# A change to a kernel

A Trainium2 kernel in Tile. Each change is traced through the code before it is run; then its result is given, and at the end why.

## The inputs

From the reference program:

~~~python
D_MODEL = 1024
BATCH = 1
SEQ = 512
DEPTH = 1
CHUNK = 64
Q_BLOCK = 128
HEAD_DIM = 64
N_HEADS_SB = 8
N_HEADS_FOX = 8
D_SB = N_HEADS_SB * HEAD_DIM
D_FOX = N_HEADS_FOX * HEAD_DIM
N_BRANCH = 2
IN_SIZES = (D_SB, D_SB, D_SB, D_SB,
            D_FOX, D_FOX, D_FOX, D_FOX,
            N_HEADS_FOX,
            N_BRANCH * D_MODEL)
D_IN = sum(IN_SIZES)
EPS = 1e-6
NEG_BIG = -1e30
N_MEM = 256
MIX_WIDTH = D_MODEL
DA_WIDTH = MIX_WIDTH // 2
CV_WIDTH = MIX_WIDTH - DA_WIDTH
DA_HEADS = 4
DA_VDIM = DA_WIDTH // DA_HEADS
DA_QKDIM = DA_VDIM // 2
ROT_DIM = DA_QKDIM // 4
ROPE_THETA = 500000.0
CV_KERNEL = 31
X_HEADS = 4
X_HEAD_DIM = D_MODEL // X_HEADS
D_FF = 2816
FFN_KERNEL = 3
Q_COLS = DA_HEADS * 2 * DA_QKDIM
K_COLS = DA_HEADS * 2 * DA_QKDIM
V_COLS = DA_HEADS * DA_VDIM
CV_COLS = 2 * CV_WIDTH
IN_COLS = Q_COLS + K_COLS + V_COLS + CV_COLS
_drawn_inputs = setup_inputs
def setup_inputs(seed=0):
    out = dict(first_inputs(seed))
    for name, value in second_inputs(seed + 1).items():
        if name != "x":
            out[name + "_2"] = value
    return out
def setup_inputs(seed=0):
    import zlib
    import numpy as np
    out = dict(_drawn_inputs(seed))
    spreads = {}
    factors = {'norm_g': 5.564,
     'b_gate': 8.0,
     'norm_mix_g_2': 3.1,
     'lam_q1_2': 8.0,
     'lam_k1_2': 2.839,
     'subln_g_2': 5.929,
     'cv_dw_b_2': 3.525,
     'cv_ln_g_2': 6.006,
     'cv_ln_b_2': 6.723,
     'norm_cross_g_2': 8.0,
     'norm_mem_g_2': 8.0,
     'norm_ffn_g_2': 3.988,
     'norm_final_g_2': 2.855}
    for name, (base, spread) in spreads.items():
        noise = np.random.default_rng([zlib.crc32(name.encode()), seed]).standard_normal(out[name].shape)
        drawn = base * np.exp(spread * noise) if base else spread * noise
        out[name] = __import__('jax').numpy.asarray(drawn.astype(out[name].dtype))
    for name, factor in factors.items():
        out[name] = (out[name] * factor).astype(out[name].dtype)
    return out
~~~

## The kernel

This version passes the check below. Parts that the changes do not touch are left out, as marked.

~~~python
from contextlib import ExitStack
import concourse.bass as bass
import concourse.tile as tile
from concourse import mybir
from concourse._compat import with_exitstack
F32 = mybir.dt.float32
F32R = mybir.dt.float32r
BF16 = mybir.dt.bfloat16
I32 = mybir.dt.int32
AF = mybir.ActivationFunctionType
ALU = mybir.AluOpType
AX = mybir.AxisListType
PSUM = bass.MemoryType.PSUM
DRAM = bass.MemoryType.DRAM
P = 128
T = 512
NT = 4
D = 1024
KD = 8
NM = 256
NF = 22
EPS = 1e-6
NEG = -1e30
LAM_INIT = 0.2
PI = 3.1415925
C2PI = (6.28125, 0.0019350051879882812, 3.019813448190689e-07)
UNITS = {}
N_UNITS = 0
def _add(name, n):
    global N_UNITS
    UNITS[name] = N_UNITS
    N_UNITS += n
for _name, _n in (
    ("mk", 8), ("mv", 8), ("ada", 24), ("va", 4), ("za", 4), ("zb", 4), ("qa", 4), ("ka", 4),
    ("wf", 1), ("vb", 4), ("qb", 4), ("kb", 4), ("g", 16), ("osb", 4), ("ofox", 4), ("wout", 8),
    ("u2", 8), ("v2", 4), ("q2", 4), ("k2", 4), ("wo2a", 4), ("wo2c", 4), ("cq", 8), ("co", 8),
    ("up", 44), ("down", 24),
):
    _add(_name, _n)
VEC = {}
N_VEC = 0
def _vadd(name, n):
    global N_VEC
    VEC[name] = (N_VEC, n)
    N_VEC += n
for _name, _n in (
    ("c", 8), ("b_shift", 8), ("b_scale", 8), ("b_mgate", 8), ("norm_g", 8), ("b_gate", 16),
    ("final_g", 8), ("g_mix", 8), ("g_cross", 8), ("g_mem", 8), ("g_ffn", 8), ("g_final", 8),
    ("subln", 1), ("cv_b", 4), ("ln_g", 4), ("ln_b", 4), ("cv_w", 4 * 31), ("ffn_w", 44 * 3),
    ("b_forget", 1), ("m_hi", 1), ("m_lo", 1),
):
    _vadd(_name, _n)
CST = {"ident": (0, 128), "freq": (128, 8), "msb": (136, 128), "mfox": (264, 128), "sel": (392, 256)}
N_CST = 648
START_LO = "P"
B1_LO = "DP"
B2_LO = "P"
DENSE_LO = "DP"
FFN_LO = "DP"
CONV_POOL = 7
@with_exitstack
def block_kernel(ctx, tc, wts, vec, lam_v, cst, x_t, mem_t, pos, out):
    nc = tc.nc
    pe, act, dve, pool = nc.tensor, nc.scalar, nc.vector, nc.gpsimd
    def f32(ap):
        return ap.bitcast(F32)
    const = ctx.enter_context(tc.tile_pool(name="const", bufs=1))
    wrp = ctx.enter_context(tc.tile_pool(name="wr", bufs=3))
    whp = ctx.enter_context(tc.tile_pool(name="wh", bufs=3))
    wlp = ctx.enter_context(tc.tile_pool(name="wl", bufs=3))
    hp = ctx.enter_context(tc.tile_pool(name="h", bufs=24))
    smp = ctx.enter_context(tc.tile_pool(name="small", bufs=2))
    dramp = ctx.enter_context(tc.tile_pool(name="dram", bufs=1, space=DRAM))
    ps = ctx.enter_context(tc.tile_pool(name="ps", bufs=1, space=PSUM))
    def ps_lin(n=T):
        return ps.tile([P, n], F32, tag="lin", bufs=3, name="lin")
    def ps_z():
        return ps.tile([P, T], F32, tag="z", bufs=3, name="z")
    def ps_pv():
        return ps.tile([P, T], F32, tag="pv", bufs=1, name="pv")
    def ps_sm():
        return ps.tile([P, T], F32, tag="sm", bufs=1, name="sm")
    def htile(dt=F32R):
        return hp.tile([P, T], dt, tag="h", name="h")
    def mm(o, lhsT, rhs, start, stop):
        pe.matmul(o, lhsT=lhsT, rhs=rhs, start=start, stop=stop, skip_group_check=True)
    def load(i, n=D):
        raw = wrp.tile([P, D], F32, tag="wr", name="wr")
        nc.sync.dma_start(out=raw[:, :n], in_=wts[i, :, :n])
        return raw
    lo_on = {"D": dve, "P": pool}
    lo_seq = ["D", 0]
    def lo_engine():
        lo_seq[1] += 1
        return lo_on[lo_seq[0][lo_seq[1] % len(lo_seq[0])]]
    def split(raw, n=D):
        hi = whp.tile([P, D], F32R, tag="wh", name="wh")
        lo = wlp.tile([P, D], F32R, tag="wl", name="wl")
        act.copy(out=hi[:, :n], in_=raw[:, :n])
        lo_engine().tensor_tensor(out=lo[:, :n], in0=raw[:, :n], in1=f32(hi[:, :n]), op=ALU.subtract)
        return hi, lo
    def unit(name, j, n=D):
        return split(load(UNITS[name] + j, n), n)
    def mm3(o, wh, wl, xh, xl, start, stop):
        mm(o, wh, xh, start, False)
        mm(o, wh, xl, False, False)
        mm(o, wl, xh, False, stop)
    def lin_k(o, w, off, xs, start=True, stop=True):
        wh, wl = w
        n = len(xs)
        for j, (xh, xl) in enumerate(xs):
            c = slice(off + j * P, off + (j + 1) * P)
            mm3(o, wh[:, c], wl[:, c], xh, xl, start and j == 0, stop and j == n - 1)
    def chunk(name, c, xs):
        o = ps_lin()
        lin_k(o, unit(name, c), 0, xs)
        return o
    def tok(name, xs, half):
        banks = [ps_lin(), ps_lin()]
        for kk in range(2):
            wh, wl = unit(name, 2 * half + kk)
            for j in range(4):
                k = 4 * kk + j
                xh, xl = xs[k]
                c = slice(j * 256, (j + 1) * 256)
                for i in range(NT):
                    o = banks[i // 2][:, (i % 2) * 256:(i % 2) * 256 + 256]
                    t = slice(i * P, (i + 1) * P)
                    mm(o, xh[:, t], wh[:, c], k == 0 and i % 2 == 0, False)
                    mm(o, xh[:, t], wl[:, c], False, False)
                    mm(o, xl[:, t], wh[:, c], False, k == 7)
        return banks
    def split_sb(src, hi=None, lo=None):
        hi = htile() if hi is None else hi
        lo = htile() if lo is None else lo
        act.copy(out=hi, in_=src)
        dve.tensor_tensor(out=lo, in0=src, in1=f32(hi), op=ALU.subtract)
        return hi, lo
    def scaled_split(src, g):
        hi, lo = htile(), htile()
        act.activation(out=hi, in_=src, func=AF.Identity, scale=g)
        dve.scalar_tensor_tensor(out=lo, in0=src, scalar=g, in1=f32(hi), op0=ALU.mult, op1=ALU.subtract)
        return hi, lo
    vecs = const.tile([P, N_VEC], F32, name="vecs")
    idf = const.tile([P, P + 8], F32, name="idf")
    start = ExitStack()
    st = start.enter_context(tc.tile_pool(name="start", bufs=1))
    memt = st.tile([P, KD, NM], F32, name="memt")
    xt0 = st.tile([P, KD, T], F32, name="xt0")
    csts = st.tile([P, N_CST], F32, name="csts")
# ... lines 151 to 155 left out
    def V(name, j=0, n=1):
        o = VEC[name][0] + j
        return vecs[:, o:o + n]
    def C(name):
        o, n = CST[name]
        return csts[:, o:o + n]
    ones = const.tile([P, P], F32, name="ones")
    dve.memset(ones, 1.0)
    ident = idf[:, :P]
    freq = idf[:, P:]
    identb = const.tile([P, P], BF16, name="identb")
    msb = const.tile([P, P], BF16, name="msb")
    mfox = const.tile([P, P], BF16, name="mfox")
    def col_sums(accs):
        o = ps_sm()
        for a, acc in enumerate(accs):
            for i in range(NT):
                pe.matmul(o[:, a * NT + i:a * NT + i + 1], lhsT=acc[:, i * P:(i + 1) * P],
                          rhs=ones[:, 0:1], start=True, stop=True)
        return o[:, :len(accs) * NT]
    def rsq_v(o, v):
        w = o.shape[1]
        y, t, g = (smp.tile([P, 16], F32, tag="rq" + n, name="rq")[:, :w] for n in "ytg")
        dve.tensor_scalar(out=y.bitcast(I32), in0=v.bitcast(I32), scalar1=1, scalar2=None,
                          op0=ALU.arith_shift_right)
        dve.tensor_scalar(out=y.bitcast(I32), in0=y.bitcast(I32), scalar1=-1, scalar2=0x5F3759DF,
                          op0=ALU.mult, op1=ALU.add)
        dve.tensor_scalar(out=g, in0=v, scalar1=-0.5, scalar2=None, op0=ALU.mult)
        for n in range(3):
            dve.tensor_tensor(out=t, in0=y, in1=y, op=ALU.mult)
            dve.tensor_tensor(out=t, in0=t, in1=g, op=ALU.mult)
            dve.scalar_tensor_tensor(out=o if n == 2 else y, in0=t, scalar=1.5, in1=y, op0=ALU.add, op1=ALU.mult)
    def rsq(o, src, n):
        v = smp.tile([P, 16], F32, tag="rv", name="rv")[:, :o.shape[1]]
        dve.tensor_scalar(out=v, in0=src, scalar1=1.0 / n, scalar2=EPS, op0=ALU.mult, op1=ALU.add)
        rsq_v(o, v)
    def bcast(col, o, nt=NT):
        dg = smp.tile([P, NT, P], F32, tag="dg", bufs=1, name="dg")
        for i in range(nt):
            dve.tensor_scalar(out=dg[:, i], in0=ident, scalar1=col[:, i:i + 1], scalar2=None, op0=ALU.mult)
        b = ps_sm()
        pe.matmul(b[:, :nt * P], lhsT=ones, rhs=dg[:, :nt].rearrange("p a b -> p (a b)"), start=True, stop=True)
        act.copy(out=o, in_=b[:, :nt * P])
    def add_squares(acc, src, first, scale=1.0):
        if first:
            act.activation(out=acc, in_=src, func=AF.Square, scale=scale)
        else:
            q = smp.tile([P, T], F32, tag="sq", name="sq")
            act.activation(out=q, in_=src, func=AF.Square, scale=scale)
            pool.tensor_tensor(out=acc, in0=acc, in1=q, op=ALU.add)
    msum = ps_sm()
    for k in range(KD):
        q = st.tile([P, NM], F32, tag="msq", bufs=2, name="msq")
        act.activation(out=q, in_=memt[:, k], func=AF.Square)
        for i in range(2):
            mm(msum[:, i:i + 1], q[:, i * P:(i + 1) * P], ones[:, 0:1], k == 0 and i == 0, k == KD - 1)
    mrc = st.tile([P, 2], F32, name="mrc")
    rsq(mrc, msum[:, :2], D)
    mrb = st.tile([P, NM], F32, name="mrb")
    bcast(mrc, mrb, 2)
    mh = st.tile([P, KD, NM], F32R, name="mh")
    ml = st.tile([P, KD, NM], F32R, name="ml")
    for k in range(KD):
        g = V("g_mem", k)
        act.activation(out=mh[:, k], in_=memt[:, k], func=AF.Identity, scale=g)
        dve.scalar_tensor_tensor(out=ml[:, k], in0=memt[:, k], scalar=g, in1=f32(mh[:, k]),
                                 op0=ALU.mult, op1=ALU.subtract)
    acc3 = st.tile([P, 3, D], F32, name="acc3")
    def ada_k(part, k):
        raw = st.tile([P, D], F32, tag="ar", bufs=3, name="ar")
        nc.sync.dma_start(out=raw, in_=wts[UNITS["ada"] + part * KD + k])
        if k == 0:
            dve.tensor_scalar(out=acc3[:, part], in0=raw, scalar1=V("c", 0), scalar2=None, op0=ALU.mult)
        else:
            dve.scalar_tensor_tensor(out=acc3[:, part], in0=raw, scalar=V("c", k), in1=acc3[:, part],
                                     op0=ALU.mult, op1=ALU.add)
    def ada_end(part):
        o = ps_sm()
        for j in range(KD):
            pe.matmul(o[:, j:j + 1], lhsT=acc3[:, part, j * P:(j + 1) * P], rhs=ones[:, 0:1], start=True, stop=True)
        return o[:, :KD]
    shift = const.tile([P, KD], F32, name="shift")
    gain = const.tile([P, KD], F32, name="gain")
    mgate = const.tile([P, KD], F32, name="mgate")
    kv_d = dramp.tile([4, P, D], F32, name="kv_d")
    ma_d = dramp.tile([KD, P, T], F32, name="ma_d")
    kts = st.tile([P, KD, NM], F32, name="kts")
    vts = st.tile([P, 2, D], F32, name="vts")
    ms = [(mh[:, k], ml[:, k]) for k in range(KD)]
    def mem_k(c):
        o = ps_lin()
        lin_k(o[:, :NM], unit("mk", c), 0, ms)
        dve.tensor_tensor(out=kts[:, c], in0=o[:, :NM], in1=mrb, op=ALU.mult)
    def mem_v(h):
        o = ps_lin()
        for kk in range(2):
            wh, wl = unit("mv", 2 * h + kk)
            for j in range(4):
                k = 4 * kk + j
                c = slice(j * 256, (j + 1) * 256)
                for i in range(2):
                    oo = o[:, i * 256:(i + 1) * 256]
                    t = slice(i * P, (i + 1) * P)
                    mm(oo, mh[:, k, t], wh[:, c], k == 0 and i == 0, False)
                    mm(oo, mh[:, k, t], wl[:, c], False, False)
                    mm(oo, ml[:, k, t], wh[:, c], False, k == 7)
# ... lines 262 to 265 left out
    xacc = st.tile([P, T], F32, name="xacc")
    xrc = st.tile([P, NT], F32, name="xrc")
    xrb = st.tile([P, T], F32, name="xrb")
    def x_in():
        for k in range(0, KD, 2):
            nc.sync.dma_start(out=xt0[:, k:k + 2], in_=x_t[k * P:(k + 2) * P].rearrange("(k p) t -> p k t", p=P))
        nc.sync.dma_start(out=csts, in_=cst)
        for k in range(KD):
            add_squares(xacc, xt0[:, k], k == 0)
        rsq(xrc, col_sums([xacc]), D)
        bcast(xrc, xrb)
        for k in range(KD):
            pool.tensor_tensor(out=xt0[:, k], in0=xt0[:, k], in1=xrb, op=ALU.mult)
# ... lines 279 to 293 left out
    for k in range(KD):
        xk = xt0[:, k]
        dve.tensor_scalar(out=xk, in0=xk, scalar1=gain[:, k:k + 1], scalar2=shift[:, k:k + 1],
                          op0=ALU.mult, op1=ALU.add)
        hs.append(split_sb(xk))
    dve.tensor_copy(out=identb, in_=ident)
    dve.tensor_copy(out=msb, in_=C("msb"))
    dve.tensor_copy(out=mfox, in_=C("mfox"))
    for i in range(2):
        nc.sync.dma_start(out=kv_d[i], in_=kts[:, 4 * i:4 * i + 4].rearrange("p a b -> p (a b)"))
# ... lines 304 to 307 left out
    dve.tensor_tensor(out=mgate, in0=o, in1=V("b_mgate", 0, KD), op=ALU.add)
    lamv = st.tile([P, 256], F32, name="lamv")
    nc.sync.dma_start(out=lamv, in_=lam_v)
    lamt = st.tile([P, 2, 64], F32, name="lamt")
    lams = st.tile([P, 2], F32, name="lams")
    lv = lamv.rearrange("p (a b d) -> p a b d", a=2, b=2)
    dve.tensor_tensor(out=lamt, in0=lv[:, :, 0], in1=lv[:, :, 1], op=ALU.mult)
    dve.tensor_reduce(out=lams, in_=lamt, axis=AX.X, op=ALU.add)
    act.activation(out=lams, in_=lams, func=AF.Exp)
    lam = const.tile([P, 1], F32, name="lam")
    dve.tensor_tensor(out=lam, in0=lams[:, 0:1], in1=lams[:, 1:2], op=ALU.subtract)
    dve.tensor_scalar(out=lam, in0=lam, scalar1=LAM_INIT, scalar2=None, op0=ALU.add)
    start.close()
    ROWS = (((0, 0),), ((1, 0), (3, 384)), ((2, 0),))
    BW = (512, 512, 256)
    COLS = (((3, 0),), ((2, 0), (0, 384)), ((1, 0),))
    def qk_tiles(ap, n=10):
        return [ap.tile([P, T], F32R, tag="qk", bufs=n, name="qk") for _ in range(5)]
    E, O = slice(0, 64), slice(64, 128)
    def q_stack(o, scale, qe, qo):
        act.activation(out=qe[E], in_=o[E], func=AF.Copy, scale=scale)
        act.activation(out=qo[O], in_=o[O], func=AF.Copy, scale=scale)
        dve.scalar_tensor_tensor(out=qe[O], in0=o[E], scalar=scale, in1=f32(qe[E]), op0=ALU.mult, op1=ALU.subtract)
        dve.scalar_tensor_tensor(out=qo[E], in0=o[O], scalar=scale, in1=f32(qo[O]), op0=ALU.mult, op1=ALU.subtract)
    def k_stack(o, ke, ko, kl):
        act.copy(out=ke[E], in_=o[E])
        act.copy(out=ko[O], in_=o[O])
        nc.sync.dma_start(out=f32(ke[O]), in_=f32(ke[E]))
        nc.sync.dma_start(out=f32(ko[E]), in_=f32(ko[O]))
        dve.tensor_tensor(out=kl[E], in0=o[E], in1=f32(ke[E]), op=ALU.subtract)
        dve.tensor_tensor(out=kl[O], in0=o[O], in1=f32(ko[O]), op=ALU.subtract)
    def row_scores(zz, i, odd, qkt, mask, first, extra=None):
        qe, qo, ke, ko, kl = qkt
        q, k, r = (qo, ko, O) if odd else (qe, ke, E)
        t = slice(i * P, (i + 1) * P)
        mm(zz, q[:, t], k[:, i * P:], first, False)
        mm(zz, q[r, t], kl[r, i * P:], False, False)
        if extra is not None:
            sel, f = extra
            mm(zz, sel, f[:, i * P:], False, False)
        mm(zz[:, :P], identb, mask, False, True)
    def transposed(pt, ap):
        out_ = {}
        where = {i: (b, o) for b, parts in enumerate(ROWS) for i, o in parts}
        for b, parts in enumerate(COLS):
            z = ps_z()
            for c, o in parts:
                for i in range(c + 1):
                    rb_, ro = where[i]
                    ro += (c - i) * P
                    pe.transpose(z[:, o + i * P:o + (i + 1) * P], pt[rb_][:, ro:ro + P], ident)
            hi = ap.tile([P, BW[b]], F32R, tag=f"th{b}", bufs=1, name="th")
            lo = ap.tile([P, BW[b]], F32R, tag=f"tl{b}", bufs=1, name="tl")
            split_sb(z[:, :BW[b]], hi, lo)
            for c, o in parts:
                w = (c + 1) * P
                out_[c] = (hi[:, o:o + w], lo[:, o:o + w])
        return out_
    def p_tiles(ap):
        return [ap.tile([P, BW[b]], F32, tag=f"p{b}", bufs=2, name="p") for b in range(3)]
    b1 = ExitStack()
    b1p = b1.enter_context(tc.tile_pool(name="b1", bufs=1))
    gp = b1.enter_context(tc.tile_pool(name="gp", bufs=1))
    selr = gp.tile([P, 2, P], F32R, name="selr")
    sels = gp.tile([P, 2, P], F32, name="sels")
    nc.sync.dma_start(out=sels.rearrange("p a b -> p (a b)"), in_=cst[:, CST["sel"][0]:])
    pool.tensor_scalar(out=selr, in0=sels, scalar1=1.0, scalar2=None, op0=ALU.mult)
    at_st = ExitStack()
    ap = at_st.enter_context(tc.tile_pool(name="att", bufs=1))
    def values(name):
        v = ap.tile([P, NT, 4, 4, 64], F32R, tag="v", name="v")
        for half in range(2):
            for tp, o in enumerate(tok(name, hs, half)):
                for a in range(2):
                    i = 2 * tp + a
                    src = o[:, a * 256:(a + 1) * 256].rearrange("p (j e d) -> p j e d", j=2, e=2)
                    vi = v[:, i, 2 * half:2 * half + 2]
                    act.copy(out=vi[:, :, 0:4:3], in_=src)
                    dve.tensor_tensor(out=vi[:, :, 1:3], in0=src, in1=f32(vi[:, :, 0:4:3]), op=ALU.subtract)
        return v
    def silu(name, c):
        o = chunk(name, c, hs)
        t = ap.tile([P, T], F32, tag="zs", bufs=4, name="zs")
        act.activation(out=t, in_=o, func=AF.Sigmoid)
        dve.tensor_tensor(out=t, in0=o, in1=t, op=ALU.mult)
        return t
    def qk(qn, kn, c):
        qe, qo, ke, ko, kl = qkt = qk_tiles(ap)
        q_stack(chunk(qn, c, hs), 0.125, qe, qo)
        k_stack(chunk(kn, c, hs), ke, ko, kl)
        return qkt
    def head_out(v, p, odd, tt, zs):
        pv = ps_pv()
        for c in (3, 2, 1, 0):
            w = (c + 1) * P
            vs = v[:, c, p, 2 * odd:2 * odd + 2].rearrange("p a d -> p (a d)")
            mm(pv[:, :w], vs, tt[c][0], c == 3, False)
            mm(pv[:, :w], vs, tt[c][1], False, c == 0)
        r, x = (O, E) if odd else (E, O)
        y = ap.tile([P, T], F32, tag="y", bufs=2, name="y")
        act.copy(out=y[r], in_=pv[x])
        dve.tensor_tensor(out=y[r], in0=pv[r], in1=y[r], op=ALU.add)
        pool.tensor_tensor(out=zs[r], in0=zs[r], in1=y[r], op=ALU.mult)
    def stick_head(qkt, v, p, odd, zs):
        pt = p_tiles(ap)
        for b, parts in enumerate(ROWS):
            z = ps_z()
            w = BW[b]
            for i, o in parts:
                row_scores(z[:, o:o + T - i * P], i, odd, qkt, msb, o == 0)
            om = ap.tile([P, T], F32, tag="om", bufs=2, name="om")
            act.activation(out=om[:, :w], in_=z[:, :w], func=AF.Sigmoid, scale=-1.0)
            act.activation(out=pt[b], in_=z[:, :w], func=AF.Sigmoid)
            for i, o in parts:
                e = o + T - i * P - 1
                dve.tensor_tensor_scan(out=om[:, o:e], data0=om[:, o:e], data1=om[:, o:e], initial=1.0,
                                       op0=ALU.mult, op1=ALU.bypass)
                (dve if b == 0 else pool).tensor_tensor(out=pt[b][:, o + 1:e + 1], in0=pt[b][:, o + 1:e + 1],
                                                        in1=om[:, o:e], op=ALU.mult)
        head_out(v, p, odd, transposed(pt, ap), zs)
    lo_seq[0] = B1_LO
    ya = []
# ... lines 430 to 434 left out
        zs = silu("za", p)
# ... lines 436 to 443 left out
    ft = gp.tile([P, T], F32, tag="f", bufs=3, name="ft")
    fm = gp.tile([P, T], F32, tag="f", bufs=3, name="fm")
    nF = gp.tile([P, T], F32R, name="nF")
# ... lines 447 to 454 left out
    fh = gp.tile([P, T], F32R, tag="f", bufs=3, name="fh")
# ... lines 456 to 459 left out
    def gate_chunk(c):
        o = chunk("g", c, hs)
        t = gp.tile([P, T], F32, tag="gt", bufs=8, name="gt")
        act.activation(out=t, in_=o, func=AF.Sigmoid, bias=V("b_gate", c))
        return t
    g0 = []
    def first_branch(j):
        w = unit("osb", j)
        for b in range(2):
            o = ps_lin()
            lin_k(o, w, b * 512, ya)
            c = 2 * j + b
            dve.tensor_tensor(out=g0[c], in0=o, in1=g0[c], op=ALU.mult)
            nc.sync.dma_start(out=ma_d[c], in_=g0[c])
    def fox_head(qkt, v, p, odd, zs):
        pt = p_tiles(ap)
        q32 = slice(32 * p, 32 * p + 32)
        for b, parts in enumerate(ROWS):
# ... lines 478 to 481 left out
            for i, o in parts:
                zz = z[:, o:o + T - i * P]
                pp = pt[b][:, o:o + T - i * P]
                nm = smp.tile([P, 1], F32, tag="nm", bufs=4, name="nm")
                dve.reduce_max(out=nm, in_=zz, axis=AX.X, negate=True)
                sm = smp.tile([P, 1], F32, tag="smc", bufs=4, name="smc")
# ... lines 488 to 508 left out
    xr_st = ctx.enter_context(tc.tile_pool(name="xres", bufs=1, side="right"))
    xr = xr_st.tile([P, KD, T], F32, name="xr")
# ... lines 511 to 514 left out
    for j in range(4):
        w = unit("ofox", j)
        for b in range(2):
# ... lines 518 to 520 left out
            ma = gp.tile([P, T], F32, tag="f", bufs=3, name="ma")
            nc.sync.dma_start(out=ma, in_=ma_d[c])
            dve.tensor_tensor(out=g1[c], in0=o, in1=g1[c], op=ALU.mult)
            dve.tensor_tensor(out=g1[c], in0=g1[c], in1=ma, op=ALU.add)
            merged.append(split_sb(g1[c]))
    gfm = const.tile([P, KD], F32, name="gfm")
    dve.tensor_tensor(out=gfm, in0=V("final_g", 0, KD), in1=V("g_mix", 0, KD), op=ALU.mult)
    nacc = xr_st.tile([P, 2, T], F32, name="nacc")
    us = []
    for c in range(KD):
        o = chunk("wout", c, merged)
        xc = xr[:, c]
        dve.scalar_tensor_tensor(out=xc, in0=o, scalar=mgate[:, c:c + 1], in1=xc, op0=ALU.mult, op1=ALU.add)
        us.append(scaled_split(xc, gfm[:, c:c + 1]))
        add_squares(nacc[:, 0], xc, c == 0)
        add_squares(nacc[:, 1], xc, c == 0, scale=V("final_g", c))
    b1.close()
    r1c = const.tile([P, NT], F32, name="r1c")
    r12c = const.tile([P, NT], F32, name="r12c")
    rb = xr_st.tile([P, 2, T], F32, name="rb")
    cs = col_sums([nacc[:, 0], nacc[:, 1]])
    t4 = const.tile([P, NT], F32, name="t4")
    t5 = const.tile([P, NT], F32, name="t5")
    dve.tensor_scalar(out=t4, in0=cs[:, 0:NT], scalar1=1.0 / D, scalar2=EPS, op0=ALU.mult, op1=ALU.add)
    dve.tensor_scalar(out=t5, in0=cs[:, NT:2 * NT], scalar1=1.0 / D, scalar2=None, op0=ALU.mult)
    dve.scalar_tensor_tensor(out=t5, in0=t4, scalar=EPS, in1=t5, op0=ALU.mult, op1=ALU.add)
    rsq_v(r12c, t5)
    bcast(r12c, rb[:, 0])
    rsq_v(r1c, t4)
    bcast(r1c, rb[:, 1])
    for c in range(KD):
        dve.scalar_tensor_tensor(out=xr[:, c], in0=xr[:, c], scalar=V("final_g", c), in1=rb[:, 1],
                                 op0=ALU.mult, op1=ALU.mult)
    b2 = ExitStack()
    b2p = b2.enter_context(tc.tile_pool(name="b2", bufs=1))
    lo_seq[0] = B2_LO
    PADW = T + 30
    cps = []
    for c in range(4):
        cp = b2p.tile([P, PADW], F32, tag="cp", bufs=5, name="cp")
        pool.memset(cp[:, T:], 0.0)
        oa = chunk("u2", c, us)
        ob = chunk("u2", 4 + c, us)
        sg = b2p.tile([P, T], F32, tag="cpr", bufs=2, name="sg")
        dve.tensor_tensor(out=cp[:, :T], in0=oa, in1=rb[:, 0], op=ALU.mult)
        dve.tensor_tensor(out=sg, in0=ob, in1=rb[:, 0], op=ALU.mult)
        act.activation(out=sg, in_=sg, func=AF.Sigmoid)
        pool.tensor_tensor(out=cp[:, :T], in0=cp[:, :T], in1=sg, op=ALU.mult)
        cps.append(cp)
    posi = b2p.tile([P, NT], I32, name="posi")
    nc.sync.dma_start(out=posi, in_=pos)
    posf = b2p.tile([P, NT], F32, name="posf")
    dve.tensor_copy(out=posf, in_=posi)
    ang = b2p.tile([P, NT, 8], F32, name="ang")
    rk = b2p.tile([P, NT, 8], F32, name="rk")
    rkh = b2p.tile([P, NT, 8], F32, name="rkh")
    cosb = b2p.tile([P, NT, 8], F32, name="cosb")
    sinb = b2p.tile([P, NT, 8], F32, name="sinb")
    for i in range(NT):
        dve.tensor_scalar(out=ang[:, i], in0=freq, scalar1=posf[:, i:i + 1], scalar2=None, op0=ALU.mult)
    MAGIC = 12582912.0
    def ts(o, i, a, op):
        dve.tensor_scalar(out=o, in0=i, scalar1=a, scalar2=None, op0=op)
    ts(rk, ang, 0.15915494309189535, ALU.mult)
    ts(rk, rk, MAGIC, ALU.add)
    ts(rk, rk, -MAGIC, ALU.add)
    ts(rkh, rk, MAGIC * 2048.0, ALU.add)
    ts(rkh, rkh, -MAGIC * 2048.0, ALU.add)
    dve.tensor_tensor(out=rk, in0=rk, in1=rkh, op=ALU.subtract)
    for cc in C2PI:
        for kk in (rkh, rk):
# ... lines 592 to 597 left out
    sg8 = b2p.tile([P, 1], F32, name="sg8")
    dve.tensor_scalar(out=sg8, in0=V("subln"), scalar1=1.0 - LAM_INIT, scalar2=None, op0=ALU.mult)
    def rotated(name, half):
        res = []
        for tp, o in enumerate(tok(name, us, half)):
            qs = htile(F32).rearrange("p (a b) -> p a b", a=2)
            for a in range(2):
                act.activation(out=qs[:, a], in_=o[:, a * 256:(a + 1) * 256], func=AF.Copy,
                               scale=r12c[:, 2 * tp + a:2 * tp + a + 1])
            g = qs.rearrange("p a (g d) -> p a g d", d=64)
            t1, t2 = g[:, :, :, 0:8], g[:, :, :, 8:16]
            cb = cosb[:, 2 * tp:2 * tp + 2].unsqueeze(2).to_broadcast([P, 2, 4, 8])
            sb_ = sinb[:, 2 * tp:2 * tp + 2].unsqueeze(2).to_broadcast([P, 2, 4, 8])
            ra, rb_, rc, rd = (smp.tile([P, 2, 4, 8], F32, tag="ro" + x, name="ro") for x in "abcd")
            dve.tensor_tensor(out=ra, in0=t1, in1=cb, op=ALU.mult)
            dve.tensor_tensor(out=rb_, in0=t2, in1=sb_, op=ALU.mult)
            dve.tensor_tensor(out=rc, in0=t2, in1=cb, op=ALU.mult)
            dve.tensor_tensor(out=rd, in0=t1, in1=sb_, op=ALU.mult)
            dve.tensor_tensor(out=t1, in0=ra, in1=rb_, op=ALU.subtract)
            dve.tensor_tensor(out=t2, in0=rc, in1=rd, op=ALU.add)
            res.append(qs)
        return res
    def head_t(qs, a):
        z = ps_z()
        for i in range(NT):
            pe.transpose(z[:, i * P:(i + 1) * P], qs[i // 2][:, i % 2, a * P:(a + 1) * P], ident)
        return z
    v2h = b2p.tile([P, NT, T], F32R, name="v2h")
    v2l = b2p.tile([P, NT, T], F32R, name="v2l")
    def values2(half):
        for tp, o in enumerate(tok("v2", us, half)):
            for a in range(2):
                i = 2 * tp + a
                oo = o[:, a * 256:(a + 1) * 256]
                s = (slice(None), i, slice(half * 256, half * 256 + 256))
                act.activation(out=v2h[s], in_=oo, func=AF.Copy, scale=r12c[:, i:i + 1])
                dve.scalar_tensor_tensor(out=v2l[s], in0=oo, scalar=r12c[:, i:i + 1], in1=f32(v2h[s]),
                                         op0=ALU.mult, op1=ALU.subtract)
    at = []
    arc = b2p.tile([P, 4, NT], F32, name="arc")
    def diff_head(h, qs, ks):
        qe, qo, ke, ko, kl = qkt = qk_tiles(b2p, 11)
        q_stack(head_t(qs, h % 2), 0.125, qe, qo)
        k_stack(head_t(ks, h % 2), ke, ko, kl)
        pt = [b2p.tile([P, BW[b]], F32, tag=f"p{b}", bufs=2, name="p") for b in range(3)]
        for b, parts in enumerate(ROWS):
            for i, o in parts:
                n = T - i * P
                pp = [pt[b][:, o:o + n], b2p.tile([P, T], F32, tag="pq", bufs=2, name="pq")[:, :n]]
                sc = []
                for m in range(2):
                    z = ps_z()[:, :n]
                    row_scores(z, i, m, qkt, mfox, True)
                    nm = smp.tile([P, 1], F32, tag="nm", bufs=4, name="nm")
                    dve.reduce_max(out=nm, in_=z, axis=AX.X, negate=True)
                    s_ = smp.tile([P, 1], F32, tag="smc", bufs=4, name="smc")
                    act.activation(out=pp[m], in_=z, func=AF.Exp, bias=nm, accum_out=s_)
                    dve.reciprocal(out=s_, in_=s_)
                    sc.append(s_)
                dve.tensor_tensor(out=sc[1], in0=sc[1], in1=lam, op=ALU.mult)
                dve.tensor_scalar(out=pp[1], in0=pp[1], scalar1=sc[1], scalar2=None, op0=ALU.mult)
                dve.scalar_tensor_tensor(out=pp[0], in0=pp[0], scalar=sc[0], in1=pp[1],
                                         op0=ALU.mult, op1=ALU.subtract)
        tt = transposed(pt, b2p)
        pv = ps_pv()
        for c in (3, 2, 1, 0):
            hc = slice(h * P, (h + 1) * P)
            mm3(pv[:, :(c + 1) * P], v2h[:, c, hc], v2l[:, c, hc], tt[c][0], tt[c][1], c == 3, c == 0)
        ah = b2p.tile([P, T], F32, tag="at", bufs=4, name="ah")
        aq = smp.tile([P, T], F32, tag="sq", name="aq")
        act.copy(out=ah, in_=pv)
        act.activation(out=aq, in_=pv, func=AF.Square)
        dve.tensor_copy(out=arc[:, h], in_=col_sums([aq]))
        at.append(ah)
    for half in range(2):
        qs = rotated("q2", half)
        ks = rotated("k2", half)
        values2(half)
        for a in range(2):
            diff_head(2 * half + a, qs, ks)
    cacc = []
    for c in range(4):
        cp = cps[c]
        def tap(j):
            return cp[:, 30 - j:30 - j + T], V("cv_w", c * 31 + j)
        ca = b2p.tile([P, PADW], F32, tag="cp", bufs=5, name="ca")[:, :T]
        x_, w_ = tap(0)
        dve.tensor_scalar(out=ca, in0=x_, scalar1=w_, scalar2=V("cv_b", c), op0=ALU.mult, op1=ALU.add)
        cb_ = rb[:, 1]
        for j in range(1, 1 + CONV_POOL):
            x_, w_ = tap(j)
            if j == 1:
                act.activation(out=cb_, in_=x_, func=AF.Copy, scale=w_)
            else:
                pr = b2p.tile([P, T], F32, tag="cpr", bufs=2, name="cpr")
# ... lines 693 to 697 left out
        dve.tensor_tensor(out=ca, in0=ca, in1=cb_, op=ALU.add)
        cacc.append(ca)
    lsum = nacc[:, 0]
    pool.tensor_tensor(out=lsum, in0=cacc[0], in1=cacc[1], op=ALU.add)
    pool.tensor_tensor(out=lsum, in0=lsum, in1=cacc[2], op=ALU.add)
    dve.tensor_tensor(out=lsum, in0=lsum, in1=cacc[3], op=ALU.add)
    muc = b2p.tile([P, NT], F32, name="muc")
    mub = nacc[:, 1]
    dve.tensor_scalar(out=muc, in0=col_sums([lsum]), scalar1=1.0 / T, scalar2=None, op0=ALU.mult)
    bcast(muc, mub)
    for c in range(4):
        dve.tensor_tensor(out=cacc[c], in0=cacc[c], in1=mub, op=ALU.subtract)
        add_squares(lsum, cacc[c], c == 0)
    rsq(muc, col_sums([lsum]), T)
    bcast(muc, mub)
    y2c = []
    for c in range(4):
        dve.tensor_tensor(out=cacc[c], in0=cacc[c], in1=mub, op=ALU.mult)
        act.activation(out=cacc[c], in_=cacc[c], func=AF.Silu, scale=V("ln_g", c), bias=V("ln_b", c))
        y2c.append(split_sb(cacc[c]))
    y2a = []
    rsq(arc.rearrange("p a b -> p (a b)"), arc.rearrange("p a b -> p (a b)"), P)
    for h in range(4):
        ar = smp.tile([P, T], F32, tag="sq", name="ar")
        bcast(arc[:, h], ar)
        dve.tensor_tensor(out=at[h], in0=at[h], in1=ar, op=ALU.mult)
        y2a.append(scaled_split(at[h], sg8))
    lo_seq[0] = DENSE_LO
    for j in range(4):
        w = unit("wo2a", j)
        for b in range(2):
            c = 2 * j + b
            o = ps_lin()
            lin_k(o, w, b * 512, y2a)
            dve.tensor_tensor(out=xr[:, c], in0=o, in1=xr[:, c], op=ALU.add)
    us = []
    for j in range(4):
        w = unit("wo2c", j)
        for b in range(2):
            c = 2 * j + b
            o = ps_lin()
            lin_k(o, w, b * 512, y2c)
            xc = xr[:, c]
            dve.tensor_tensor(out=xc, in0=o, in1=xc, op=ALU.add)
            us.append(scaled_split(xc, V("g_cross", c)))
            add_squares(nacc[:, 0], xc, c == 0)
    b2.close()
    rsq(r1c, col_sums([nacc[:, 0]]), D)
    bcast(r1c, rb[:, 0])
    b3 = ExitStack()
    b3p = b3.enter_context(tc.tile_pool(name="b3", bufs=1))
    kvs = []
    for i in range(4):
        raw = wrp.tile([P, D], F32, tag="wr", name="wr")
        nc.sync.dma_start(out=raw, in_=kv_d[i])
        hi = b3p.tile([P, D], F32R, name=f"kvh{i}")
        lo = b3p.tile([P, D], F32R, name=f"kvl{i}")
        act.copy(out=hi, in_=raw)
        pool.tensor_tensor(out=lo, in0=raw, in1=f32(hi), op=ALU.subtract)
        kvs.append((hi, lo))
    os_ = []
    def cross_q(h):
        qh = []
        for a in range(2):
            o = chunk("cq", 2 * h + a, us)
            qf = b3p.tile([P, T], F32, tag="qf", bufs=2, name="qf")
            dve.scalar_tensor_tensor(out=qf, in0=o, scalar=1.0 / 16.0, in1=rb[:, 0], op0=ALU.mult, op1=ALU.mult)
            hi, lo = (b3p.tile([P, T], F32R, tag="cq", bufs=8, name="cq") for _ in range(2))
            qh.append(split_sb(qf, hi=hi, lo=lo))
        return qh
    def cross_head(h, qh):
        pt = b3p.tile([P, NT, NM], F32, tag="pt", bufs=2, name="pt")
        for tp in range(2):
            z = ps_z()
            for b in range(2):
                i = 2 * tp + b
                t = slice(i * P, (i + 1) * P)
                for a in range(2):
                    c = 2 * h + a
                    kh, kl = kvs[c // 4]
                    kc = slice((c % 4) * NM, (c % 4 + 1) * NM)
                    mm3(z[:, b * NM:(b + 1) * NM], qh[a][0][:, t], qh[a][1][:, t], kh[:, kc], kl[:, kc],
                        a == 0 and b == 0, a == 1)
            nm = smp.tile([P, 2], F32, tag="nm2", bufs=4, name="nm2")
            z3 = z.rearrange("p (a b) -> p a b", a=2)
            dve.reduce_max(out=nm, in_=z3, axis=AX.X, negate=True)
            sm = smp.tile([P, 2], F32, tag="sm2", bufs=4, name="sm2")
            for b in range(2):
                act.activation(out=pt[:, 2 * tp + b], in_=z3[:, b], func=AF.Exp, bias=nm[:, b:b + 1],
                               accum_out=sm[:, b:b + 1])
            dve.reciprocal(out=sm, in_=sm)
            for b in range(2):
                dve.tensor_scalar(out=pt[:, 2 * tp + b], in0=pt[:, 2 * tp + b], scalar1=sm[:, b:b + 1], scalar2=None,
                                   op0=ALU.mult)
        ptt = []
        for j in range(2):
            z = ps_z()
            for i in range(NT):
                pe.transpose(z[:, i * P:(i + 1) * P], pt[:, i, j * P:(j + 1) * P], ident)
            hi = b3p.tile([P, T], F32R, tag="pth", bufs=3, name="pth")
            lo = b3p.tile([P, T], F32R, tag="ptl", bufs=3, name="ptl")
            ptt.append(split_sb(z, hi=hi, lo=lo))
        for a in range(2):
            pv = ps_pv()
            cc = slice(h * NM + a * P, h * NM + (a + 1) * P)
            for j in range(2):
                vh, vl = kvs[2 + j]
                mm3(pv, vh[:, cc], vl[:, cc], ptt[j][0], ptt[j][1], j == 0, j == 1)
            os_.append(split_sb(pv))
    nxt = cross_q(0)
    for h in range(4):
        cur = nxt
        cross_head(h, cur)
        if h < 3:
            nxt = cross_q(h + 1)
    us = []
    for c in range(KD):
        o = chunk("co", c, os_)
        xc = xr[:, c]
        dve.tensor_tensor(out=xc, in0=o, in1=xc, op=ALU.add)
        us.append(scaled_split(xc, V("g_ffn", c)))
        add_squares(nacc[:, 0], xc, c == 0)
    b3.close()
    rsq(r1c, col_sums([nacc[:, 0]]), D)
    bcast(r1c, rb[:, 0])
    b4 = ExitStack()
    b4p = b4.enter_context(tc.tile_pool(name="b4", bufs=1))
    zs = []
    lo_seq[0] = FFN_LO
    def ztile(i):
        if i < 4:
            return htile()
        return b4p.tile([P, T], F32R, tag="zz", bufs=2 * (NF - 4), name="zz")
    def conv3(c):
        o = chunk("up", c, us)
        up = b4p.tile([P, T + 2], F32, tag="up", bufs=2, name="up")
        pool.memset(up[:, T:], 0.0)
        dve.tensor_tensor(out=up[:, :T], in0=o, in1=rb[:, 0], op=ALU.mult)
        r = b4p.tile([P, T], F32, tag="cv", bufs=3, name="cv")
        act.activation(out=r, in_=up[:, 2:], func=AF.Copy, scale=V("ffn_w", c * 3))
        for j in (1, 2):
            dve.scalar_tensor_tensor(out=r, in0=up[:, 2 - j:2 - j + T], scalar=V("ffn_w", c * 3 + j), in1=r,
                                     op0=ALU.mult, op1=ALU.add)
        return r
    for i in range(NF):
# ... lines 843 to 846 left out
        hi, lo = ztile(i), ztile(i)
        zs.append(split_sb(a, hi=hi, lo=lo))
    lo_seq[0] = DENSE_LO
    for c in range(KD):
# ... lines 851 to 866 left out
    def cols(w):
        k, n = w.shape
        return w.reshape(k // P, P, n // P, P).transpose(2, 1, 0, 3).reshape(n // P, P, k)
    def halves(w):
        n = w.shape[1]
        return w.reshape(2, 4, P, n // 256, 256).transpose(3, 0, 2, 1, 4).reshape(n // 128, P, D)
# ... lines 873 to 903 left out
    def put(name, v):
        o, n = VEC[name]
        vec[:, o:o + n] = v.reshape(n, P).T
# ... lines 907 to 929 left out
    lam = np.concatenate([np.broadcast_to(i[k], (P, 64)) for k in ("lam_q1_2", "lam_k1_2", "lam_q2_2", "lam_k2_2")], 1)
# ... lines 931 to 944 left out
def _build(arrays):
    import concourse.bacc as _bacc
    nc = _bacc.Bacc("TRN2", target_bir_lowering=False, num_devices=1)
    ins, args = {}, []
    for name, a in arrays.items():
        ins[f"in_{name}"] = a
        args.append(nc.dram_tensor(f"in_{name}", a.shape, mybir.dt.from_np(a.dtype), kind="ExternalInput").ap())
    args.append(nc.dram_tensor("out_0", (D, T), F32, kind="ExternalOutput").ap())
    with tile.TileContext(nc, schedule_with_timeline_sim=True) as tc:
        block_kernel(tc, *args)
    return nc, ins
def kernel(**inputs):
    import numpy as np
    from concourse.bass_utils import run_bass_kernel_spmd as _run
    nc, ins = _build(_layout({k: np.asarray(v) for k, v in inputs.items()}))
    r = _run(nc, [ins], core_ids=[0])
    return np.ascontiguousarray(r.results[0]["out_0"].T[::-1])[None]
~~~

## The check

Each version is built for the chip and then run in the instruction-level simulator with its race detector on. The run must end, and the outputs must be finite and agree with the reference within bounds. A version can fail by a data race, a semaphore race, a deadlock, NaN or inf, wrong values, a read of memory that it has not written, or a refusal by the build. The simulator fills memory that was never written with NaN and refuses most reads of bytes that still belong to an earlier tile. Tile gives a tile its slot at its first write; tiles of one tag take their slots in the order in which the code first writes them, while other ready work may be reordered; a deadlock over slots is found when the kernel is built.

## Change 1, to the kernel above

~~~diff
--- before.py
+++ after.py
@@ -33,7 +33,7 @@
 for _name, _n in (
     ("mk", 8), ("mv", 8), ("ada", 24), ("va", 4), ("za", 4), ("zb", 4), ("qa", 4), ("ka", 4),
     ("wf", 1), ("vb", 4), ("qb", 4), ("kb", 4), ("g", 16), ("osb", 4), ("ofox", 4), ("wout", 8),
-    ("u2", 8), ("v2", 4), ("q2", 4), ("k2", 4), ("wo2a", 4), ("wo2c", 4), ("cq", 8), ("co", 8),
+    ("u2", 8), ("v2", 4), ("q2", 4), ("k2", 4), ("wo2c", 4), ("wo2a", 4), ("cq", 8), ("co", 8),
     ("up", 44), ("down", 24),
 ):
     _add(_name, _n)
@@ -58,6 +58,7 @@
 DENSE_LO = "DP"
 FFN_LO = "DP"
 CONV_POOL = 7
+QK_BUFS = 8
 @with_exitstack
 def block_kernel(ctx, tc, wts, vec, lam_v, cst, x_t, mem_t, pos, out):
     nc = tc.nc
@@ -174,6 +175,15 @@
                           rhs=ones[:, 0:1], start=True, stop=True)
         return o[:, :len(accs) * NT]
     def rsq_v(o, v):
+        w = o.shape[1]
+        t = smp.tile([P, 16], F32, tag="rq", name="rq")[:, :w]
+        act.activation(out=t, in_=v, func=AF.Sqrt)
+        dve.reciprocal(out=o, in_=t)
+        dve.tensor_tensor(out=t, in0=o, in1=o, op=ALU.mult)
+        dve.tensor_tensor(out=t, in0=t, in1=v, op=ALU.mult)
+        dve.tensor_scalar(out=t, in0=t, scalar1=-0.5, scalar2=1.5, op0=ALU.mult, op1=ALU.add)
+        dve.tensor_tensor(out=o, in0=o, in1=t, op=ALU.mult)
+    def rsq_bits(o, v):
         w = o.shape[1]
         y, t, g = (smp.tile([P, 16], F32, tag="rq" + n, name="rq")[:, :w] for n in "ytg")
         dve.tensor_scalar(out=y.bitcast(I32), in0=v.bitcast(I32), scalar1=1, scalar2=None,
@@ -317,6 +327,8 @@
     lam = const.tile([P, 1], F32, name="lam")
     dve.tensor_tensor(out=lam, in0=lams[:, 0:1], in1=lams[:, 1:2], op=ALU.subtract)
     dve.tensor_scalar(out=lam, in0=lam, scalar1=LAM_INIT, scalar2=None, op0=ALU.add)
+    nlam = const.tile([P, 1], F32, name="nlam")
+    dve.tensor_scalar(out=nlam, in0=lam, scalar1=-1.0, scalar2=None, op0=ALU.mult)
     start.close()
     ROWS = (((0, 0),), ((1, 0), (3, 384)), ((2, 0),))
     BW = (512, 512, 256)
@@ -633,31 +645,37 @@
                 act.activation(out=v2h[s], in_=oo, func=AF.Copy, scale=r12c[:, i:i + 1])
                 dve.scalar_tensor_tensor(out=v2l[s], in0=oo, scalar=r12c[:, i:i + 1], in1=f32(v2h[s]),
                                          op0=ALU.mult, op1=ALU.subtract)
-    at = []
-    arc = b2p.tile([P, 4, NT], F32, name="arc")
     def diff_head(h, qs, ks):
-        qe, qo, ke, ko, kl = qkt = qk_tiles(b2p, 11)
+        qe, qo, ke, ko, kl = qkt = qk_tiles(b2p, QK_BUFS)
         q_stack(head_t(qs, h % 2), 0.125, qe, qo)
         k_stack(head_t(ks, h % 2), ke, ko, kl)
-        pt = [b2p.tile([P, BW[b]], F32, tag=f"p{b}", bufs=2, name="p") for b in range(3)]
+        pt, pq = ([b2p.tile([P, BW[b]], F32, tag=f"p{b}", bufs=4, name="p") for b in range(3)] for _ in range(2))
+        s0 = smp.tile([P, NT], F32, tag="s0", name="s0")
         for b, parts in enumerate(ROWS):
+            w = BW[b]
+            if 2 * w <= T:
+                zb = ps_z()
+                zs = [zb[:, :w], zb[:, w:2 * w]]
+            else:
+                zs = [ps_z(), ps_z()]
+            for m in range(2):
+                for i, o in parts:
+                    row_scores(zs[m][:, o:o + T - i * P], i, m, qkt, mfox, o == 0 and (m == 0 or 2 * w > T))
             for i, o in parts:
-                n = T - i * P
-                pp = [pt[b][:, o:o + n], b2p.tile([P, T], F32, tag="pq", bufs=2, name="pq")[:, :n]]
-                sc = []
-                for m in range(2):
-                    z = ps_z()[:, :n]
-                    row_scores(z, i, m, qkt, mfox, True)
-                    nm = smp.tile([P, 1], F32, tag="nm", bufs=4, name="nm")
-                    dve.reduce_max(out=nm, in_=z, axis=AX.X, negate=True)
-                    s_ = smp.tile([P, 1], F32, tag="smc", bufs=4, name="smc")
-                    act.activation(out=pp[m], in_=z, func=AF.Exp, bias=nm, accum_out=s_)
-                    dve.reciprocal(out=s_, in_=s_)
-                    sc.append(s_)
-                dve.tensor_tensor(out=sc[1], in0=sc[1], in1=lam, op=ALU.mult)
-                dve.tensor_scalar(out=pp[1], in0=pp[1], scalar1=sc[1], scalar2=None, op0=ALU.mult)
-                dve.scalar_tensor_tensor(out=pp[0], in0=pp[0], scalar=sc[0], in1=pp[1],
-                                         op0=ALU.mult, op1=ALU.subtract)
+                n = slice(o, o + T - i * P)
+                nm = smp.tile([P, 2], F32, tag="nm2", bufs=4, name="nm2")
+                s_ = smp.tile([P, 1], F32, tag="smc", bufs=4, name="smc")
+                if 2 * w <= T:
+                    dve.reduce_max(out=nm, in_=zb[:, :2 * w].rearrange("p (a b) -> p a b", a=2), axis=AX.X, negate=True)
+                else:
+                    for m in range(2):
+                        dve.reduce_max(out=nm[:, m:m + 1], in_=zs[m][:, n], axis=AX.X, negate=True)
+                act.activation(out=pq[b][:, n], in_=zs[1][:, n], func=AF.Exp, bias=nm[:, 1:2], accum_out=s_)
+                act.activation(out=pt[b][:, n], in_=zs[0][:, n], func=AF.Exp, bias=nm[:, 0:1], accum_out=s0[:, i:i + 1])
+                dve.reciprocal(out=s_, in_=s_)
+                dve.scalar_tensor_tensor(out=s_, in0=s0[:, i:i + 1], scalar=nlam, in1=s_, op0=ALU.mult, op1=ALU.mult)
+                dve.scalar_tensor_tensor(out=pt[b][:, n], in0=pq[b][:, n], scalar=s_, in1=pt[b][:, n],
+                                         op0=ALU.mult, op1=ALU.add)
         tt = transposed(pt, b2p)
         pv = ps_pv()
         for c in (3, 2, 1, 0):
@@ -667,14 +685,21 @@
         aq = smp.tile([P, T], F32, tag="sq", name="aq")
         act.copy(out=ah, in_=pv)
         act.activation(out=aq, in_=pv, func=AF.Square)
-        dve.tensor_copy(out=arc[:, h], in_=col_sums([aq]))
-        at.append(ah)
+        dve.scalar_tensor_tensor(out=s0, in0=s0, scalar=EPS, in1=s0, op0=ALU.mult, op1=ALU.mult)
+        dve.scalar_tensor_tensor(out=s0, in0=col_sums([aq]), scalar=1.0 / P, in1=s0, op0=ALU.mult, op1=ALU.add)
+        rsq_bits(s0, s0)
+        ar = smp.tile([P, T], F32, tag="sq", name="ar")
+        bcast(s0, ar)
+        dve.tensor_tensor(out=ah, in0=ah, in1=ar, op=ALU.mult)
+        y2a.append((ah, None))
+    y2a = []
     for half in range(2):
         qs = rotated("q2", half)
         ks = rotated("k2", half)
         values2(half)
         for a in range(2):
             diff_head(2 * half + a, qs, ks)
+    y2a = [scaled_split(t, sg8) for t, _ in y2a]
     cacc = []
     for c in range(4):
         cp = cps[c]
@@ -715,28 +740,21 @@
         dve.tensor_tensor(out=cacc[c], in0=cacc[c], in1=mub, op=ALU.mult)
         act.activation(out=cacc[c], in_=cacc[c], func=AF.Silu, scale=V("ln_g", c), bias=V("ln_b", c))
         y2c.append(split_sb(cacc[c]))
-    y2a = []
-    rsq(arc.rearrange("p a b -> p (a b)"), arc.rearrange("p a b -> p (a b)"), P)
-    for h in range(4):
-        ar = smp.tile([P, T], F32, tag="sq", name="ar")
-        bcast(arc[:, h], ar)
-        dve.tensor_tensor(out=at[h], in0=at[h], in1=ar, op=ALU.mult)
-        y2a.append(scaled_split(at[h], sg8))
     lo_seq[0] = DENSE_LO
+    for j in range(4):
+        w = unit("wo2c", j)
+        for b in range(2):
+            c = 2 * j + b
+            o = ps_lin()
+            lin_k(o, w, b * 512, y2c)
+            dve.tensor_tensor(out=xr[:, c], in0=o, in1=xr[:, c], op=ALU.add)
+    us = []
     for j in range(4):
         w = unit("wo2a", j)
         for b in range(2):
             c = 2 * j + b
             o = ps_lin()
             lin_k(o, w, b * 512, y2a)
-            dve.tensor_tensor(out=xr[:, c], in0=o, in1=xr[:, c], op=ALU.add)
-    us = []
-    for j in range(4):
-        w = unit("wo2c", j)
-        for b in range(2):
-            c = 2 * j + b
-            o = ps_lin()
-            lin_k(o, w, b * 512, y2c)
             xc = xr[:, c]
             dve.tensor_tensor(out=xc, in0=o, in1=xc, op=ALU.add)
             us.append(scaled_split(xc, V("g_cross", c)))
~~~

### Trace

**Step 1. Hunks.**
- `UNITS`: `wo2c` and `wo2a` swap; DRAM indices of `wts`.
- `QK_BUFS = 8`: slots of tag `qk` in `b2p`.
- New `rsq_v` (Sqrt, reciprocal, one Newton step), tag `rq` in `smp`; the old body becomes `rsq_bits`.
- `nlam`: new `const` tile.
- `diff_head`: `at`, `arc`, tag `pq` go; `p0..p2` get `bufs=4` and two tiles per head; new `s0`; PSUM tag `z` used in pairs; tags `nm2`, `smc`; new `start` flag.
- Tail of `diff_head`: per-head norm through `sq`, `dg`, PSUM `sm`; `scaled_split` into tag `h` moves ahead of the convolution.
- Projections: `wo2c` first, then `wo2a`.

**Step 2. Unit order.** `unit` reads `UNITS[name] + j`, by name. The lines of `_layout` that fill `wts` are left out, and the diff does not touch them.

**Step 3. `rsq_v`.** `o` = 1/sqrt(v), then `t = o*o*v`, `t = 1.5 - 0.5t`, `o = o*t`: one Newton step. `v` is read after `o` is written, so does `o` alias `v` anywhere? `rsq` passes a fresh `rv` tile; the direct calls are `rsq_v(r12c, t5)` and `rsq_v(r1c, t4)`, distinct tiles. Every `v` carries an `EPS` term, so it is positive. The Trainium skill, "ScalarE: Activation LUTs", warns of a 65536 ULP budget for sqrt, 2^16/2^23 = 0.8%; the step leaves 1.5·(0.008)² ≈ 1e-4 at that worst case, and at the measured 58 ULP (7e-6) it leaves rounding only. Neighbouring Sigmoid activations cost table loads.

**Step 4. `rsq_bits(s0, s0)` aliases.** `v` is read by the shift into `y` and by `g = -0.5*v`; `o` is written only at `n == 2`. The input is consumed first. `nlam` is written once, after `lam`, before B2.

**Step 5. Score groups.** b=0: w=512, two banks, flag `o == 0 and (m == 0 or 1024 > 512)` is true for both m. b=1: w=512; per bank i=1 covers columns 0:384 with start, i=3 covers 384:512 without. b=2: w=256, `2*256 <= 512`, one bank; m=0 starts on 0:256, m=1 writes 256:512 with the flag false. Does a matmul without start add onto stale data? The Trainium skill, "PSUM — Partial Sum Buffer", states that the first flag clears the bits over the whole bank on the written quadrants, and that a later matmul overwrites where the bit is clear; groups need disjoint columns. Outputs span 128 partitions, the columns are disjoint, each bank gets one start, and the page states matmuls complete in program order. Columns 384:512 and 256:512 are overwritten, then accumulated.

**Step 6. Maxima.** For b=2 the reduce over `[P, 2, 256]` fills `nm[:, 0]` for m=0 and `nm[:, 1]` for m=1; `parts` has one entry, n = 0:256, the full width. Otherwise both columns are written per part. `pt[1]` and `pq[1]` get 0:384 and 384:512, all of their 512 columns. `s0` columns are written for i = 0, 1, 3, 2, all four, before the tail reads them. ScalarE and VectorE on one bank are serialised by Tile's same-bank tracking.

**Step 7. Arithmetic.** `s_` = (s0·(−lam))·(1/s1); `pt` = e1·s_ + e0 = s0·(e0/s0 − lam·e1/s1), the old rows scaled by s0 per query. So `pv` = s0·y. The tail forms EPS·s0² + Σpv²/128 = s0²(mean y² + EPS), whose inverse root times `ah` gives y/sqrt(mean y² + EPS), the old value. Do the layouts match? `s0[p, i]` is query i·128+p; `col_sums` column i, partition p, is column i·128+p of `aq`, and `transposed` puts query block i at columns i·128. s0 lies in [1, 512] after max subtraction, so growth stays within 512² in the squares. The `col_sums` operand is the only PSUM input, on VectorE, which is legal.

**Step 8. Small tags.** `z`, 3 slots: b=0 takes two, b=1 takes the third and then needs a b=0 bank, released by the Exps, which need only b=0 matmuls. `qk`, 8 slots: head 1's `qe, qo, ke` fit, `ko, kl` need head 0's scores finished, which depend on nothing of head 1. `p{b}`: 2 of 4 per head. `at`: 4 tiles, 4 slots, released by `scaled_split`. `sq`: `aq` is released by `col_sums`, then `ar`. No cycle among these.

**Step 9. Tag `h`, 24 slots: does the moved split overflow?** In B2 `us` holds 16. Each half adds 4 rotated tiles: 20. Half 1's four are written while half 0's may live: 24, exactly full. `us` is last read by `values2(1)`, so it is free before head 3 ends. `y2a` takes 8, `y2c` 8: 16. The new `us` needs 16. With `wo2c` first, all `y2c` readers finish without needing an `h` slot, so `y2c` is released; `y2a` 8 + `us` 16 = 24. The projection fits, as in the old order with the roles swapped. The split of head 0 may be ready early, but its tiles are first written after half 1's rotated tiles in tag order, and then wait only for half 0's tiles or `us`.

**Step 10. Space in `b2p`.** `qk` 11→8: −6144 B; `pq` removed: −4096 B; `arc`: −64 B; `p0..p2` from 2·5120 to 4·5120: +10240 B. Net −64 B. `smp` gains `rq` 2·64 B, `s0` 2·16 B, before padding; `nm2` (4·8 B) already belongs to `smp` through `cross_head`; `const` gains 4 B. The total cannot be formed from the printed lines; growth is a few hundred bytes at most.

**Step 11. Projection order and removed waits.** `xr` receives both sums, in the other order, and `us` and `nacc[:, 0]` are taken in the second loop after both additions; `nacc[:, 0]` as `lsum` was last read before `y2c`. The removed block held only Tile-tracked accesses; the read of `ah` by `scaled_split` follows its last multiply through the tile's dependency.

**Step 12. Weighing.** No fault follows from the printed lines. The riskiest new access is the m=1 score write into `zb[:, 256:512]` without start, closed by `o == 0 and (m == 0 or 2 * w > T)`, which starts the bank once at m=0. Left open, in rank order: the unseen fill of `wts` after the unit swap, which would give wrong values if it went by position; SBUF headroom at build; the exactly full `h` tag. The forecast is a pass.

Verdict before the run: it passes the check (chance of passing: 77 in 100).

### Result

The version failed with a data race.

~~~text
PsumBankConflict: PSUM bank conflict (core 0): PE WRITE(z_5660) and the earlier PE WRITE(z_5660) both use PSUM bank 4, partitions 0-31, and nothing orders them: the earlier instruction is PE instruction #3340 and engine PE is only synchronized with PE instructions through #3310. PSUM collision: two Tensor Engine matmuls from different row tiles (stationary operands at SBUF partitions 0 and 64, tiling mode 64x128) write the same PSUM bank quadrant (partitions 0-127 and 0-127) without ordering. The PE array runs different row tiles of one tiling mode concurrently; on trn2 this is NRT error 1004 (PSUM_COLLISION) at 4 or more fp32 columns per matmul and silently wrong sums at 1-2 columns.
Prior Instruction I-5662 :  PE Matmult out=[dt.float32@z_5660_set:[[512, 128], [1, 256]]] in=[dt.float32r@qk_5583_set+256:[[512, 64], [1, 256]], dt.float32r@qk_5579_set+256:[[512, 64], [1, 128]]] start_tensor_calc=False stop_tensor_calc=False tile_size=(64, 128) tile_position=(0, 0) 
Current Instruction I-5665 :  PE Matmult out=[dt.float32@z_5660_set+256:[[512, 128], [1, 256]]] in=[dt.float32r@qk_5583_set+33024:[[512, 64], [1, 256]], dt.float32r@qk_5580_set+33024:[[512, 64], [1, 128]]] start_tensor_calc=False stop_tensor_calc=False tile_size=(64, 128) tile_position=(64, 0) 
~~~

## Trying a fix

The message names two TensorE writes to one tile, `z_5660`: I-5662 from row tile (0, 0) into columns 0:256, and current I-5665 from row tile (64, 0) into 256:512. Width 256 is `T - i * P` at i=2, so b=2, where `2 * w <= T` makes both entries of `zs` halves of `zb`. In `row_scores`, `mm(zz, q[r, t], kl[r, i * P:], False, False)` takes partitions 0:64 for m=0 and 64:128 for m=1. Queue order does not keep different row tiles apart, and disjoint columns still share the bank. The one-bank branch set this off. The repair gives each parity its own bank, as b=0 and b=1 do; the Trainium skill, "TensorE: Matmul & The Clock Gate", describes such tiles running concurrently. The printed `stick_head` passes one `odd` per bank.

~~~diff
--- before.py
+++ after.py
@@ -653,22 +653,14 @@
         s0 = smp.tile([P, NT], F32, tag="s0", name="s0")
         for b, parts in enumerate(ROWS):
-            w = BW[b]
-            if 2 * w <= T:
-                zb = ps_z()
-                zs = [zb[:, :w], zb[:, w:2 * w]]
-            else:
-                zs = [ps_z(), ps_z()]
+            zs = [ps_z(), ps_z()]
             for m in range(2):
                 for i, o in parts:
-                    row_scores(zs[m][:, o:o + T - i * P], i, m, qkt, mfox, o == 0 and (m == 0 or 2 * w > T))
+                    row_scores(zs[m][:, o:o + T - i * P], i, m, qkt, mfox, o == 0)
             for i, o in parts:
                 n = slice(o, o + T - i * P)
                 nm = smp.tile([P, 2], F32, tag="nm2", bufs=4, name="nm2")
                 s_ = smp.tile([P, 1], F32, tag="smc", bufs=4, name="smc")
-                if 2 * w <= T:
-                    dve.reduce_max(out=nm, in_=zb[:, :2 * w].rearrange("p (a b) -> p a b", a=2), axis=AX.X, negate=True)
-                else:
-                    for m in range(2):
-                        dve.reduce_max(out=nm[:, m:m + 1], in_=zs[m][:, n], axis=AX.X, negate=True)
+                for m in range(2):
+                    dve.reduce_max(out=nm[:, m:m + 1], in_=zs[m][:, n], axis=AX.X, negate=True)
                 act.activation(out=pq[b][:, n], in_=zs[1][:, n], func=AF.Exp, bias=nm[:, 1:2], accum_out=s_)
                 act.activation(out=pt[b][:, n], in_=zs[0][:, n], func=AF.Exp, bias=nm[:, 0:1], accum_out=s0[:, i:i + 1])
~~~

Each score bank now receives one parity, hence one 64-row tile position, and `o == 0` starts each bank once. The new demand is one more `z` write per head: six score tiles over three slots. Each waits only for maxima and Exps of earlier groups, so no cycle forms. SBUF is unchanged, and the failing version already built. Code after the first B2 head has not been reached by the run; a fault there, in the values, is the remaining risk. A pass is expected. Chance of passing: 88 in 100.

The patched version passed the check.

The run confirms that with one bank per map the conflict is gone and values and slots hold; it did not run on a chip. The patch cures the fault and gives up the shared bank and the single `reduce_max` for b=2. The forecast's "Each waits only for maxima and Exps of earlier groups" is false: score tiles also reuse `z` slots of `head_t` and `transposed`, read by `q_stack`, `k_stack` and `split_sb`.

## Why change 1 failed

The message and the PSUM page that step 5 cites give the same rule: different row tiles of one tiling mode may not write one bank × quadrant together, software must order them, and a collision as wide as this one (256 fp32 columns) is error 1004; at 1-2 columns the sums are silently wrong. That page also says that PSUM writes land in issue order; the message does not accept this as ordering across row tiles.

Before the change, `z = ps_z()[:, :n]` inside `for m in range(2)` gave each map its own tile.

By the code, two 128-partition matmuls are issued between the pair. Whether they keep the writes apart on a chip is unsettled (not run).

The trace in hindsight. Step 5 went wrong. It found "one bank" for b=2, tested only the written-bits and the disjoint columns, and closed with "the page states matmuls complete in program order". It assumed that this order rules out overlapping writes. It never opened `row_scores`, where `(qo, ko, O) if odd else (qe, ke, E)` and `q[r, t]` show that m selects the row tile. The page cited in that step states the row-tile exception.

Step 6 relied on "Tile's same-bank tracking" for ScalarE and VectorE and did not ask about two TensorE writers, which get queue order only. Step 12 named the right region, `zb[:, 256:512]`, but its claim that the start flag closes the risk is false: the flag governs overwriting, not collisions. Its sentence "No fault follows from the printed lines" is false as well, since `row_scores` and the shared tile `zb` are both printed.

The counts in steps 3, 9 and 10 recount correctly. The items left open (unit swap, SBUF headroom, full `h` tag) remain in the patched version and did not fail its check.

To carry over. When a change makes several matmuls write one PSUM tile, list the start partition and partition count of every stationary operand that writes it. Matmuls from different row tiles of one tiling mode, such as partitions 0:64 and 64:128, must not write one bank × quadrant without explicit ordering, even with disjoint columns and correct start flags.
